# A change to a kernel

A Trainium2 kernel in Tile. Each change is traced through the code before it is run; then its result is given, and at the end why.

## The inputs

From the reference program:

~~~python
D_MODEL = 1024
BATCH = 1
SEQ = 512
DEPTH = 2
DEC_BATCH = 1
DEC_SEQ = 32
PAST_LEN = 512
CHUNK = 64
N_EVEN = (DEPTH + 1) // 2
N_ODD = DEPTH // 2
MIX_WIDTH = D_MODEL
SB_WIDTH = MIX_WIDTH // 2
SB_HEAD_DIM = 64
N_SB_HEADS = SB_WIDTH // SB_HEAD_DIM
SB_SCALE = SB_HEAD_DIM ** -0.5
Q_BLOCK = 128
D_RNN = MIX_WIDTH // 2
N_LRU_BLOCKS = 8
LRU_BLOCK = D_RNN // N_LRU_BLOCKS
CONV_W = 4
LRU_C = 8.0
IN_WIDTH = 3 * SB_WIDTH + 2 * D_RNN
POOL_WINDOWS = (2, 4, 8, 16)
N_POOL_GROUPS = len(POOL_WINDOWS)
POOL_GROUP = D_MODEL // N_POOL_GROUPS
POOL_BUF = max(POOL_WINDOWS) - 1
D_FF = -(-8 * D_MODEL // (3 * 256)) * 256
EPS = 1e-6
kernel_name = "stickbreak_rglru_pool_streaming_step"
_drawn_inputs = setup_inputs
def setup_inputs(seed: int = 0) -> dict:
    key = jax.random.key(seed)
    ks = jax.random.split(key, 32)
    def nrm(k, shape, scale=1.0):
        return jax.random.normal(k, shape, jnp.float32) * scale
    a0 = jax.random.uniform(ks[14], (N_EVEN, D_RNN), jnp.float32, minval=0.9, maxval=0.999) ** (1.0 / LRU_C)
    return {
        "x_prompt": nrm(ks[0], (BATCH, SEQ, D_MODEL)),
        "x_sample": nrm(ks[1], (DEC_BATCH, DEC_SEQ, D_MODEL)),
        "cache_sb_k": nrm(ks[2], (N_EVEN, DEC_BATCH, PAST_LEN, N_SB_HEADS, SB_HEAD_DIM)),
        "cache_sb_v": nrm(ks[3], (N_EVEN, DEC_BATCH, PAST_LEN, N_SB_HEADS, SB_HEAD_DIM)),
        "state_lru_h": nrm(ks[4], (N_EVEN, DEC_BATCH, D_RNN), 0.5),
        "state_lru_conv": nrm(ks[5], (N_EVEN, DEC_BATCH, CONV_W - 1, D_RNN)),
        "state_pool": nrm(ks[6], (N_ODD, DEC_BATCH, POOL_BUF, D_MODEL)),
        "hyb_w_in": nrm(ks[7], (N_EVEN, D_MODEL, IN_WIDTH), D_MODEL ** -0.5),
        "hyb_conv_w": nrm(ks[8], (N_EVEN, CONV_W, D_RNN), CONV_W ** -0.5),
        "hyb_conv_b": nrm(ks[9], (N_EVEN, D_RNN), 0.01),
        "hyb_rg_w": nrm(ks[10], (N_EVEN, N_LRU_BLOCKS, LRU_BLOCK, LRU_BLOCK), LRU_BLOCK ** -0.5),
        "hyb_rg_b": nrm(ks[11], (N_EVEN, D_RNN), 0.01),
        "hyb_ig_w": nrm(ks[12], (N_EVEN, N_LRU_BLOCKS, LRU_BLOCK, LRU_BLOCK), LRU_BLOCK ** -0.5),
        "hyb_ig_b": nrm(ks[13], (N_EVEN, D_RNN), 0.01),
        "hyb_lambda": jnp.log(a0) - jnp.log1p(-a0),
        "hyb_w_out": nrm(ks[15], (N_EVEN, MIX_WIDTH, D_MODEL), MIX_WIDTH ** -0.5),
        "pool_w": nrm(ks[16], (N_ODD, N_POOL_GROUPS, POOL_GROUP, POOL_GROUP), POOL_GROUP ** -0.5),
        "pool_scale": 1.0 + nrm(ks[17], (N_ODD, D_MODEL), 0.1),
        "norm_mix": 1.0 + nrm(ks[18], (DEPTH, D_MODEL), 0.1),
        "norm_ffn": 1.0 + nrm(ks[19], (DEPTH, D_MODEL), 0.1),
        "ffn_gate": nrm(ks[20], (DEPTH, D_MODEL, D_FF), D_MODEL ** -0.5),
        "ffn_up": nrm(ks[21], (DEPTH, D_MODEL, D_FF), D_MODEL ** -0.5),
        "ffn_down": nrm(ks[22], (DEPTH, D_FF, D_MODEL), D_FF ** -0.5),
        "norm_final": 1.0 + nrm(ks[23], (D_MODEL,), 0.1),
    }
def setup_inputs(seed=0):
    import zlib
    import numpy as np
    out = dict(_drawn_inputs(seed))
    spreads = {}
    factors = {'hyb_rg_b': 8.0, 'hyb_ig_b': 8.0}
    for name, (base, spread) in spreads.items():
        noise = np.random.default_rng([zlib.crc32(name.encode()), seed]).standard_normal(out[name].shape)
        drawn = base * np.exp(spread * noise) if base else spread * noise
        out[name] = __import__('jax').numpy.asarray(drawn.astype(out[name].dtype))
    for name, factor in factors.items():
        out[name] = (out[name] * factor).astype(out[name].dtype)
    return out
~~~

## The kernel

This version passes the check below. Parts that the changes do not touch are left out, as marked.

~~~python
import math
from contextlib import ExitStack
import concourse.bass as bass
import concourse.tile as tile
from concourse import mybir
from concourse.masks import make_identity
from concourse._compat import with_exitstack
F32 = mybir.dt.float32
F32R = mybir.dt.float32r
AF = mybir.ActivationFunctionType
ALU = mybir.AluOpType
P = 128
NS, NP = 32, 512
T = NS + NP
HN = T // 2
HALVES = ((0, slice(0, HN)), (1, slice(HN, T)))
LAST = (slice(0, NS + 256), slice(NS + 256, T))
D = 1024
KD = D // P
NH, DH = 8, 64
DR = 512
DFF = 2816
EPS = 1e-6
LT = 547
WINDOWS = (2, 4, 8, 16)
# ... lines 26 to 33 left out
):
    nc = tc.nc
    ve, ac, gp, pe = nc.vector, nc.scalar, nc.gpsimd, nc.tensor
    cst = ctx.enter_context(tc.tile_pool(name="cst", bufs=1))
    big = ctx.enter_context(tc.tile_pool(name="big", bufs=1))
    s2 = ctx.enter_context(tc.tile_pool(name="s2", bufs=2))
    psm = ctx.enter_context(tc.tile_pool(name="psm", bufs=2, space=bass.MemoryType.PSUM))
    pguard = tc.tile_pool(name="pacc", bufs=2, space=bass.MemoryType.PSUM, reuse_waits="tile")
    pacc = pguard.__enter__()
    def opened(name, side, bufs=1):
        guard = tc.tile_pool(name=name, bufs=bufs, side=side, reuse_waits="tile")
        return guard, guard.__enter__()
    lg, lp = opened("lp", "left")
    sl = ctx.enter_context(tc.tile_pool(name="sl", bufs=1, side="right"))
# ... lines 48 to 50 left out
    def nm(s):
        uid[0] += 1
        return f"{s}_{uid[0]}"
    def accp():
        return pacc.tile([P, 2, 512], F32, tag="acc", name=nm("acc"))
    def small(t="sm"):
        return psm.tile([P, 512], F32, tag=t, name=nm(t))
    turn = {"sA": 0, "sB": 0}
    def scr(t):
        i = turn[t] % 3 + 3 * (t == "sB")
        turn[t] += 1
        return sl.tile([P, 1024], F32, tag=f"w{i}", name=nm(t))
    rr = lambda ap: ap.bitcast(F32R)
    def half(ap):
        return ap.rearrange("p (a b) -> p a b", a=2)
    nosync = mybir.DependencyInfo(mybir.DependencyClass.NoSync, mybir.DependencyReason.DATA)
    phases = [[], []]
    def phase(table):
        ins = ac.preload_act_table_set(table).ins
        for p in phases[1]:
            tc.add_manual_dep(ins, p.name, nosync, reason="table")
        phases[0], phases[1] = [ins], []
    def act(*a, **k):
        i = ac.activation(*a, **k).ins
        for p in phases[0]:
            tc.add_manual_dep(i, p.name, nosync, reason="table")
        phases[1].append(i)
# ... lines 78 to 85 left out
    gvec = cst.tile([KD, P], F32, name="gvec")
    ac.dma_start(gvec, norm_mix[0].rearrange("(k p) -> k p", p=P))
    ident = cst.tile([P, P], F32, name="ident")
    make_identity(nc, ident)
    ones = cst.tile([P, P], F32, name="ones")
    gp.memset(ones, 1.0)
    eps = cst.tile([P, 1], F32, name="eps")
    gp.memset(eps, EPS)
    vec = cst.tile([96, P], F32, name="vec")
# ... lines 95 to 109 left out
    m01 = cst.tile([P, NS], F32, name="m01")
# ... lines 111 to 114 left out
    mone = cst.tile([P, NS], F32, name="mone")
    gp.tensor_scalar(mone, m01, -1.0, 1.0, op0=ALU.mult, op1=ALU.add)
    cols0 = cst.tile([P, KD], F32, name="cols0")
# ... lines 118 to 120 left out
    cols = cst.tile([P, 96], F32, name="cols")
    col = lambda i: cols[:, i : i + 1] if i >= KD else cols0[:, i : i + 1]
    def load_w(src, nk):
        raw = wp.tile([P, 8, P], F32, tag="raw", name=nm("raw"))
        nc.sync.dma_start(raw[:, :nk], src.rearrange("(k p) m -> p k m", p=P))
        hi = wp.tile([P, 8, P], F32R, tag="whi", name=nm("whi"))
        ac.activation(hi[:, :nk], raw[:, :nk], AF.Copy)
        lo = wp.tile([P, 8, P], F32R, tag="wlo", name=nm("wlo"))
        ve.tensor_tensor(lo[:, :nk], raw[:, :nk], hi[:, :nk].bitcast(F32), op=ALU.subtract)
        return hi, lo
    def mm3(ps, w, wi, xh, xl, first, last, parts):
        wh, wl = w
        seq = [(wh, xh), (wh, xl), (wl, xh)]
        for j, (a, b) in enumerate(seq):
            for h, s in parts:
                pe.matmul(ps[:, h, : s.stop - s.start], lhsT=a[:, wi, :], rhs=b[:, s],
                          start=first and j == 0, stop=last and j == 2)
    def gemm_steps(ps, src, xh, xl, order=None, parts=HALVES):
        n = src.shape[0] // P
        step = 8 if n == 8 else n // 2
        w = [None]
        def one(pos, j, i):
            if j == 0:
                w[0] = load_w(src[pos * P : (pos + step) * P, :], step)
            mm3(ps, w[0], i, xh[pos + i], xl[pos + i], pos + j == 0, pos + j == n - 1, parts)
        return [lambda a=(pos, j, i): one(*a)
                for pos in range(0, n, step) for j, i in enumerate(order or range(step))]
    def gemm(*a, **k):
        for f in gemm_steps(*a, **k):
            f()
    x = big.tile([P, KD, T], F32, name="x")
    def finish_rs(ss, parts):
        rt = s2.tile([P, 8], F32, tag="rt", name=nm("rt"), bufs=1)
        for r, c0, c1 in parts:
            act(rt[r, c0:c1], ss[r, c0:c1], AF.Sqrt, bias=eps[r], scale=1.0 / D)
            ve.reciprocal(rt[r, c0:c1], rt[r, c0:c1])
        return rt
    def spread(r, rt, ts):
        pb = small(), small()
        for t, s in enumerate(ts):
            n = s.stop - s.start
            o = pb[0][:, P * t : P * t + n] if t < 4 else pb[1][:, :n]
            pe.transpose(o, rt[:n, t : t + 1].to_broadcast([n, P]), ident[:n, :n])
        ac.activation(r[:, ts[0].start : ts[3].stop], pb[0], AF.Copy)
        ac.activation(r[:, ts[4]], pb[1][:, : ts[4].stop - ts[4].start], AF.Copy)
    class Norm:
        def __init__(self, gcol):
            self.gcol = gcol
            self.xh, self.xl = [], []
            self.acc = s2.tile([P, T + NS], F32, tag="nacc", name=nm("nacc"), bufs=1)[:, :T]
        def square(self, k):
            if k == 0:
                ac.activation(self.acc, x[:, k], AF.Square)
            else:
                t = s2.tile([P, T + NS], F32, tag="nsq", name=nm("nsq"), bufs=1)[:, :T]
                ac.activation(t, x[:, k], AF.Square)
                ve.tensor_add(self.acc, self.acc, t)
        def tiles(self, k):
            return [lp.tile([P, T], F32R, tag=f"x{p}{k}", name=nm("x" + p)) for p in "hl"]
        def split(self, k, f=None):
            g = col(self.gcol + k)
            h, l = self.tiles(k)
            (f or ac.activation)(h, x[:, k], AF.Copy, scale=g)
            ve.scalar_tensor_tensor(l, x[:, k], g, h.bitcast(F32), op0=ALU.mult, op1=ALU.subtract)
            self.xh.append(h)
            self.xl.append(l)
        def add(self, k):
            self.split(k)
            self.square(k)
        def rs_tok(self, parts):
            phase("sqrt_and_others")
            pr = small()
            sl = []
            for r0, c, a in parts:
                o = (slice(r0, r0 + a.shape[1]), c, c + 1)
                pe.matmul(pr[o[0], c : c + 1], lhsT=a, rhs=ones[:, 0:1], start=True, stop=True)
                sl.append(o)
            return finish_rs(pr, [(slice(0, P), 0, 4)] + sl[4:])
        def rs(self):
            r = self.r = s2.tile([P, T], F32, tag="rs", name=nm("rs"), bufs=1)
            ts = [slice(P * t, min(T, P * (t + 1))) for t in range(5)]
            rt = self.rs_tok([(0, t, self.acc[:, s]) for t, s in enumerate(ts)])
            return lambda: spread(r, rt, ts)
    class Norm2(Norm):
        def tiles(self, k):
            b = fb(k, "xs")
            return rr(b[:, :T]), rr(b[:, T:])
    class Forms(Norm):
        names = ("b11", "n1", "n2", "b21", "t3", "t4", "b22")
        def __init__(self, gcol, t0):
            super().__init__(gcol)
            self.f, self.d, self.t0 = {}, {}, t0
        def tmp(self, i):
            b = hp.tile([P, T], F32, tag=f"h{'hl'[i % 2]}{self.t0 + i // 2}", name=nm("tmp"))
            return b[:, :HN], b[:, HN:]
        def form(self, n):
            if n not in self.f:
                i = 2 * self.names.index(n)
                if i == 12:
                    b = fb(12, n)
                    b = b[:, :1088], b[:, 1088:]
                else:
                    b = fb(i, n), fb(i + 1, n)
                self.f[n] = [rr(t).rearrange("p (k c) -> p k c", k=4) for t in b]
            return self.f[n]
        def put(self, n, j, src, scale=None):
            h, l = [t[:, j] for t in self.form(n)]
            if scale is None:
                ac.activation(h, src, AF.Copy)
                ve.tensor_tensor(l, src, h.bitcast(F32), op=ALU.subtract)
            else:
                ac.activation(h, src, AF.Copy, scale=scale)
                ve.scalar_tensor_tensor(l, src, scale, h.bitcast(F32), op0=ALU.mult, op1=ALU.subtract)
# ... lines 234 to 239 left out
                d = self.d[j]
                self.put("b11", j, x0, g)
                ve.tensor_tensor(d, x0, x1, op=ALU.subtract)
                self.put("n1", j, d, g)
            else:
                d, g0 = self.d[j], col(self.gcol + j)
                (t, q), (r, _) = self.tmp(2 + 2 * (j % 3)), self.tmp(3 + 2 * (j % 3))
                ac.activation(t, x1, AF.Copy, scale=g)
                ve.scalar_tensor_tensor(q, d, g0, t, op0=ALU.mult, op1=ALU.add)
                self.put("n2", j, q, -1.0)
                self.put("b21", j, x0, g)
                ve.scalar_tensor_tensor(r, x[:, j, HN:], g0, t, op0=ALU.mult, op1=ALU.subtract)
                self.put("t3", j, r, -1.0)
                ve.scalar_tensor_tensor(q, x0, g, q, op0=ALU.mult, op1=ALU.subtract)
                self.put("t4", j, q, -1.0)
                self.put("b22", j, t)
            self.square(k)
    class LateForms(Forms):
        def block(self, k, h):
            j = k % 4
            if k >= 4 or not h:
                return [t[:, j] for t in self.form("b21" if k >= 4 and not h else "b22" if h else "b11")]
            if ("b12", j - j % 2) not in self.f:
                self.f["b12", j - j % 2] = [rr(t) for t in self.tmp2(4 + j // 2)]
            return [t[:, HN * (j % 2) : HN * (j % 2 + 1)] for t in self.f["b12", j - j % 2]]
        def tmp2(self, i):
            return [hp.tile([P, T], F32R if i > 3 else F32, tag=f"h{p}{i}", name=nm("tmp")) for p in "hl"]
        def add(self, k, at):
            gk, (j, i) = col(self.gcol + k), (k % 4, k % 4 // 2)
            bs = [(x[:, k, s], *self.block(k, h)) for h, s in HALVES]
            for src, h, _ in bs:
                ac.activation(h, src, AF.Copy, scale=gk)
            sq = self.acc if k == 0 else hp.tile([P, T], F32, tag=f"h{'hl'[k % 2]}0", name=nm("nsq"))
            ac.activation(sq, x[:, k], AF.Square)
            def low():
                for src, h, l in bs:
                    ve.scalar_tensor_tensor(l, src, gk, h.bitcast(F32), op0=ALU.mult, op1=ALU.subtract)
                if k:
                    ve.tensor_add(self.acc, self.acc, sq)
            if k == 0:
                two = lambda t: t.rearrange("p (j c) -> p j c", j=2)
                self.d, self.t, self.q = [[two(b) for b in self.tmp2(n)] for n in (2, 3, 1)]
            d, t = self.d[i][:, j % 2], self.t[i][:, j % 2]
            at(1, low)
            if k < 4:
                h, l = [b[:, j] for b in self.form("n1")]
                at(1, lambda: ve.tensor_tensor(d, x[:, k, :HN], x[:, k, HN:], op=ALU.subtract))
                at(2, lambda: ac.activation(h, d, AF.Copy, scale=gk))
                at(3, lambda: ve.scalar_tensor_tensor(l, d, gk, h.bitcast(F32), op0=ALU.mult, op1=ALU.subtract))
            else:
                at(1, lambda: ac.activation(t, x[:, k, HN:], AF.Copy, scale=gk))
        def sum(self, n, i, at):
            g = lambda k: col(self.gcol + k)
            d, t, q = [b[i] for b in (self.d, self.t, self.q)]
            o = d if n == "t3" else q
            h, l = [b[:, 2 * i : 2 * i + 2] for b in self.form(n)]
            def value():
                for j in range(2):
                    k = 2 * i + j
                    if n == "n2":
                        ve.scalar_tensor_tensor(q[:, j], d[:, j], g(k), t[:, j], op0=ALU.mult, op1=ALU.add)
                    elif n == "t3":
                        ve.scalar_tensor_tensor(d[:, j], x[:, k, HN:], g(k), t[:, j], op0=ALU.mult, op1=ALU.subtract)
                    else:
                        ve.scalar_tensor_tensor(q[:, j], x[:, 4 + k, :HN], g(4 + k), q[:, j], op0=ALU.mult, op1=ALU.subtract)
            at(0, value)
            at(1, lambda: ac.activation(h, o, AF.Copy, scale=-1.0))
            at(2, lambda: ve.scalar_tensor_tensor(l, o, -1.0, h.bitcast(F32), op0=ALU.mult, op1=ALU.subtract))
    warm = accp()
    for i in range(6):
        pe.matmul(warm[:, 0, :P], lhsT=ones, rhs=ones, start=True, stop=True)
    n0 = Norm(0)
    for t in range(4):
        for h in range(2):
            px = small(("sm", "z")[h])
            for k in range(4):
                pe.transpose(px[:, P * k : P * (k + 1)], xin[t][:, P * (4 * h + k) : P * (4 * h + k + 1)], ident)
            ve.tensor_copy(x[:, 4 * h : 4 * h + 4, NS + P * t : NS + P * (t + 1)], px.rearrange("p (k s) -> p k s", k=4))
    pxs = small()
    for k in range(KD):
        pe.transpose(pxs[:, NS * k : NS * (k + 1)], xsin[:NS, P * k : P * (k + 1)], ident[:NS, :NS])
    ve.tensor_copy(x[:, :, 0:NS], pxs[:, : NS * KD].rearrange("p (k s) -> p k s", k=KD))
    for k in range(KD):
# ... lines 323 to 327 left out
    ss = cst.tile([P, 8], F32, name="ss")
# ... lines 329 to 333 left out
    rs = s2.tile([P, T], F32, tag="rs", name="rs0", bufs=1)
    spread(rs, rt, [slice(NS + P * t, NS + P * (t + 1)) for t in range(4)] + [slice(0, NS)])
    rsv = half(rs)
    kcs = [lp.tile([P, 512], F32, tag=f"kc{i}", name=nm("kc")) for i in range(2)]
    bdr, bdi = [t.rearrange("p (c o) -> p c o", c=4) for t in kcs]
    for t, src in ((bdr, rg_w), (bdi, ig_w)):
        gp.memset(t, 0.0)
        wv = src[0].rearrange("(c two) i o -> two i c o", two=2)
        gp.dma_start(t[0:64, :, 0:64], wv[0])
        gp.dma_start(t[64:128, :, 64:128], wv[1])
    sp = cst.tile([P, 4], F32, name="sp")
    lq_ = cst.tile([P, 4], F32, name="lq_")
    ly = cst.tile([P, 4], F32, name="ly")
    ly2 = cst.tile([P, 4], F32, name="ly2")
# ... lines 348 to 362 left out
    spm4 = cst.tile([P, 4], F32, name="spm4")
    ve.tensor_scalar(spm4, sp, -4.0, None, op0=ALU.mult)
    sp2 = cst.tile([P, 4], F32, name="sp2")
    ve.tensor_scalar(sp2, sp, 2.0, None, op0=ALU.mult)
    gb = cst.tile([P, 8], F32, name="gb")
    ve.tensor_scalar(gb, cols[:, 68:76], 0.5, None, op0=ALU.mult)
    stt = cst.tile([P, 4, 8], F32, name="stt")
    H, lru = [], []
    for c in range(4):
        ps = accp()
        gemm(ps, W0[:, 1536 + P * c : 1536 + P * (c + 1)], n0.xh, n0.xl)
        U = scr("sA")
# ... lines 375 to 379 left out
        Y = scr("sB")
# ... lines 381 to 386 left out
        tr = hp.tile([P, 548], F32, tag=f"hh{4 + c}", name=nm("tr"))
        ti = hp.tile([P, 548], F32, tag=f"hl{c}", name=nm("ti"))
# ... lines 389 to 394 left out
        a = hp.tile([P, 548], F32, tag=f"hh{c}", name=nm("a"))
# ... lines 396 to 399 left out
    for c in range(4):
# ... lines 401 to 404 left out
        h = hp.tile([P, T], F32, tag=f"hl{4 + c}", name=nm("H"))
# ... lines 406 to 411 left out
    def states_out():
        pst = small()
        for c in range(4):
            pe.transpose(pst[:8, P * c : P * (c + 1)], stt[:, c, :], ident)
        sto = s2.tile([P, 512], F32, tag="wt", name="sto")
        ve.tensor_copy(sto[:8], pst[:8])
        gp.dma_start(h_p[0], sto[0:1])
        gp.dma_start(h_s[0], sto[1:2])
        gp.dma_start(c_p[0, 0], sto[2:5])
        gp.dma_start(c_s[0, 0], sto[5:8])
# ... lines 422 to 425 left out
    vc = [lp.tile([P, 512], F32, tag=f"vc{t}", name=nm("vc")) for t in range(4)]
# ... lines 427 to 429 left out
    def cached_k(p):
        pk = small()
        for t in range(4):
            o = 512 * (t % 2) + P * p
            pe.transpose(pk[:, P * t : P * (t + 1)], kraw[t // 2][:, o : o + P], ident)
        kc = lp.tile([P, 512], F32, tag=f"kc{p}", name=nm("kc"))
        ac.activation(kc, pk, AF.Copy)
        kcT.append(kc)
    mh = [hp.tile([P, T], F32R, tag=f"hh{p}", name=nm("mh")) for p in range(4)]
    ml = [hp.tile([P, T], F32R, tag=f"hl{p}", name=nm("ml")) for p in range(4)]
    vtm = lp.tile([P, 2048], F32, tag="vtm", name="vtm").rearrange("p (t c) -> p t c", t=4)
    vsm = lp.tile([NS, 512], F32, tag="vsm", name="vsm")
    qT, kT = [], []
    def stick(w, f):
        n = w.shape[1]
        r = f[:, ::-1]
        ve.tensor_tensor_scan(r, r, r, 1.0, op0=ALU.mult, op1=ALU.min)
        ve.tensor_mul(w[:, : n - 1], w[:, : n - 1], f[:, 1:n])
    def unit_z(p, i):
        N = P * (i + 1)
# ... lines 450 to 467 left out
    def unit_t(p, i, r):
        N = P * (i + 1)
        pw = small()
        for j in range(i + 1):
            pe.transpose(pw[:, P * j : P * (j + 1)], wts[p, i][:, r * N + P * j : r * N + P * (j + 1)], ident)
        wt = s2.tile([P, 512], F32, tag="wt", name=nm("wt"))
        ac.activation(wt[:, :N], pw[:, :N], AF.Copy)
        wts[p, i, r] = wt
    def unit_o(p, i):
        po = small()
        for r in range(2):
            for j in range(i + 1):
                pe.matmul(po[64 * r : 64 * r + 64, :P], lhsT=vtm[:, j, P * p + 64 * r : P * p + 64 * r + 64],
                          rhs=wts[p, i, r][:, P * j : P * (j + 1)], start=j == 0, stop=j == i)
        d = slice(NS + P * i, NS + P * (i + 1))
        ac.activation(mh[p][:, d], po[:, :P], AF.Copy)
        ve.tensor_tensor(ml[p][:, d], po[:, :P], mh[p][:, d].bitcast(F32), op=ALU.subtract)
    wts = {}
    def k_tok(p):
        pk = small()
        for t in range(4):
            pe.transpose(pk[:, P * t : P * (t + 1)], kT[p][:, NS + P * t : NS + P * (t + 1)], ident)
        ko = big.tile([P, 512], F32, tag="ko", name=nm("ko"))
        ac.activation(ko, pk, AF.Copy)
        nc.sync.dma_start(k_p[0, 0].rearrange("(t p) h d -> p t (h d)", p=P)[:, :, P * p : P * (p + 1)],
                          ko.rearrange("p (t c) -> p t c", t=4))
    def k_smp(p):
        pk = small()
        pe.transpose(pk[:NS, :P], kT[p][:, 0:NS], ident)
        ks = big.tile([P, 512], F32, tag="ko", name=nm("ks"))
        ac.activation(ks[:NS, :P], pk[:NS, :P], AF.Copy)
        nc.sync.dma_start(k_s[0, 0].rearrange("t h d -> t (h d)")[:, P * p : P * (p + 1)], ks[:NS, :P])
    def v_tok(p):
        pk = small()
        for t in range(4):
            pe.transpose(pk[:, P * t : P * (t + 1)], vT[p][:, NS + P * t : NS + P * (t + 1)], ident)
        ac.activation(vtm[:, :, P * p : P * (p + 1)], pk.rearrange("p (t c) -> p t c", t=4), AF.Copy)
    def v_smp(p):
        pk = small()
        pe.transpose(pk[:NS, :P], vT[p][:, 0:NS], ident)
        ac.activation(vsm[:, P * p : P * (p + 1)], pk[:NS, :P], AF.Copy)
    vT = []
    parts = {}
    def split_in(name, p, t):
        i = 4 if name == "q" else 6
        h = hp.tile([P, 512], F32R, tag=f"hh{i}", name=nm(name + "h"))
        l = hp.tile([P, 512], F32R, tag=f"hh{i + 1}", name=nm(name + "l"))
        ac.activation(h, t[:, NS:T], AF.Copy)
        ve.tensor_tensor(l, t[:, NS:T], h.bitcast(F32), op=ALU.subtract)
        parts[name, p] = h, l
    def qkv(p):
        pq, pk, pv = accp, accp, accp
        def q_out(ps):
            q = hp.tile([P, T], F32, tag=f"hh{8 + p}", name=nm("q"))
            ve.scalar_tensor_tensor(half(q[:, :T]), ps[:, :, :HN], DH ** -0.5, rsv, op0=ALU.mult, op1=ALU.mult)
            qT.append(q)
            split_in("q", p, q)
        def k_out(ps):
            k = hp.tile([P, T], F32, tag=f"hl{8 + p}", name=nm("k"))
            ve.tensor_mul(half(k[:, :T]), ps[:, :, :HN], rsv)
            kT.append(k)
            split_in("k", p, k)
        def v_out(ps):
            v = s2.tile([P, T], F32, tag=("nacc", "nsq")[p % 2], name=nm("v"), bufs=1)
            ve.tensor_mul(half(v[:, :T]), ps[:, :, :HN], rsv)
            vT.append(v)
        return [f for j, out in enumerate((q_out, k_out, v_out))
                for f in steps(W0[:, 512 * j + P * p : 512 * j + P * (p + 1)], n0.xh, n0.xl, out)]
    def steps(src, xh, xl, out, **k):
        ps = []
        def first(f):
            ps.append(accp())
            fs.extend(gemm_steps(ps[0], src, xh, xl, **k))
        fs = []
        def go(j):
            if j == 0:
                first(None)
            fs[j]()
            if j == KD - 1:
                out(ps[0])
        return [lambda j=j: go(j) for j in range(KD)]
    def v_out():
        nc.sync.dma_start(v_p[0, 0].rearrange("(t p) h d -> p t (h d)", p=P), vtm)
        nc.sync.dma_start(v_s[0, 0].rearrange("t h d -> t (h d)"), vsm)
    at = big.tile([P, P], F32, tag="at", name="at")
# ... lines 553 to 568 left out
    def sample_t(r, new):
        z = wts["s", r]
        pw = small()
        wt = s2.tile([P, 512], F32, tag="wt", name=nm("wt"))
        if new:
            pe.transpose(pw[:NS, :P], z[:, 512:T], ident)
            ac.activation(wt[:NS, :P], pw[:NS, :P], AF.Copy)
        else:
            for j in range(4):
                pe.transpose(pw[:, P * j : P * (j + 1)], z[:, P * j : P * (j + 1)], ident)
            ac.activation(wt, pw, AF.Copy)
        wts["s", r, new] = wt
    def sample_o(r):
        wt, wn = wts["s", r, 0], wts["s", r, 1]
        po = small()
        pov = po[:, :256]
        hv = lambda ap: ap.rearrange("t (p two d) -> t two p d", two=2, d=64)[:, r]
        for j in range(4):
            pe.matmul(pov, lhsT=wt[:, P * j : P * (j + 1)], rhs=hv(vc[j]), start=j == 0, stop=False)
        pe.matmul(pov, lhsT=wn[:NS, :P], rhs=hv(vsm), start=False, stop=True)
        for p in range(4):
            o = slice(32 * p, 32 * p + 32)
            ve.tensor_copy(at[o, 64 * r : 64 * r + 64], po[o, 64 * p : 64 * p + 64])
    def sample_out():
        pt = small()
        pe.transpose(pt[:, :P], at, ident)
        for p in range(4):
            ac.activation(mh[p][:, 0:NS], pt[:, NS * p : NS * (p + 1)], AF.Copy)
        for p in range(4):
            ve.tensor_tensor(ml[p][:, 0:NS], pt[:, NS * p : NS * (p + 1)], mh[p][:, 0:NS].bitcast(F32), op=ALU.subtract)
    def gate(c):
        def out(ps):
            g = hp.tile([P, T], F32, tag=f"hh{4 + c}", name=nm("G"))
            ve.tensor_mul(half(g), ps[:, :, :HN], rsv)
            t = s2.tile([P, T], F32, tag=("nacc", "nsq")[c % 2], name=nm("gt"), bufs=1)
            ac.activation(t, g, AF.Square, scale=0.044715 ** 0.5)
            ve.scalar_tensor_tensor(t, t, 1.0, g, op0=ALU.add, op1=ALU.mult)
            act(t, t, AF.Tanh, scale=(2.0 / math.pi) ** 0.5)
            ve.scalar_tensor_tensor(t, t, 1.0, g, op0=ALU.add, op1=ALU.mult)
            ve.scalar_tensor_tensor(t, t, 0.5, H[c], op0=ALU.mult, op1=ALU.mult)
            h = hp.tile([P, T], F32R, tag=f"hh{4 + c}", name=nm("mh"))
            l = hp.tile([P, T], F32R, tag=f"hl{4 + c}", name=nm("ml"))
            ac.activation(h, t, AF.Copy)
            ve.tensor_tensor(l, t, h.bitcast(F32), op=ALU.subtract)
            mh.append(h)
            ml.append(l)
        return steps(W0[:, 2048 + P * c : 2048 + P * (c + 1)], n0.xh, n0.xl, out)
    def add_x(ps, m):
        ve.tensor_add(half(x[:, m]), half(x[:, m]), ps[:, :, :HN])
    n1 = []
    def mix_out(m):
        def out(ps):
            add_x(ps, m)
            if m > 1:
                n1[0].add(m)
        return steps(w_out[0][:, P * m : P * (m + 1)], mh, ml, out, order=(4, 5, 6, 0, 1, 2, 7, 3))
# ... lines 625 to 649 left out
    lp2 = ctx.enter_context(tc.tile_pool(name="lp2", bufs=1, side="left", reuse_waits="tile"))
    def fb(i, n):
        return lp2.tile([P, 2176 if i == 12 else 1088], F32, tag=f"fb{i}", name=nm(n))
    spare, held = list(range(6)), {}
    def slot(n, dt=F32):
        i = spare.pop(0)
        t = (sl if i < 6 else sl2).tile([P, 1024], dt, tag=f"w{i}", name=nm(n))
        held[id(t)] = t, i
        return t
    def give(*ts):
        for t in ts:
            spare.append(held.pop(id(t))[1])
    v = lambda ap: ap.rearrange("p (u k m) -> p u k m", u=2, k=4)
    PAIRS = DFF // P // 2
    class Steps:
        def __init__(self):
            self.now, self.todo = 0, []
        def later(self, n, f):
            self.todo.append((self.now + n, f))
        def tick(self, sup=None):
            self.now += 1
            due = [t for t in self.todo if t[0] <= self.now]
            self.todo = [t for t in self.todo if t[0] > self.now]
            for _, f in due:
                f()
            if sup:
                sup.ahead()
        def flush(self):
            while self.todo:
                self.tick()
    beat = Steps()
    class Supply:
        def __init__(self, l, plain=False):
            self.l, self.raw, self.w, self.start = l, {}, {}, None
            self.ops = []
            for fp in range(PAIRS):
                self.base = 22 * fp - (6 if plain else 8) * bool(fp)
                (self.pair if fp or not plain else self.plain)(fp)
            self.base += 22
            self.rows(PAIRS, ((-15, -9), (-14, -8), (-12, -6), (-11, -4)))
            self.ops.sort(key=lambda o: o[0])
        def due(self, fp):
            k = (fp - 1) // 2
            fs = [f for f in (4 * k - 2, 4 * k - 1, 4 * k + 1, 4 * k) if f >= 0]
            return fs if fp else [], (0, 1) if fp == PAIRS else (1 - fp % 2,)
        def rows(self, fp, at):
            fs, hs = self.due(fp)
            for (t0, t1), (f, h) in zip(at, [(f, h) for h in hs for f in fs[::2]]):
                r = ffn_down[self.l][P * (f // 2 * 2) : P * (f // 2 * 2 + 2), 512 * h : 512 * (h + 1)]
                r = r.rearrange("(i p) c -> p i c", p=P)
                self.load(t0, (f // 2, h), lambda t, r=r: nc.sync.dma_start(t.rearrange("p (i c) -> p i c", i=2), r))
                self.split(t1, (f // 2, h), (f // 2, h))
        def row(self, f, h):
            return [t.rearrange("p (i c) -> p i c", i=2)[:, f % 2] for t in self.need((f // 2, h))]
        def op(self, at, cost, f):
            self.ops.append((self.base + at, cost, f))
        def load(self, at, n, f):
            def go():
                self.raw[n] = slot(f"r{n[0]}")
                f(self.raw[n])
            self.op(at, 1, go)
        def split(self, at, n, *drop):
            def go():
                hi, lo, raw = slot(f"h{n[0]}", F32R), slot(f"l{n[0]}", F32R), self.raw[n]
                ac.activation(hi, raw, AF.Copy)
                ve.tensor_tensor(lo, raw, hi.bitcast(F32), op=ALU.subtract)
                self.w[n] = hi, lo
                give(*[self.raw.pop(d) for d in drop])
            self.op(at, 2, go)
        def blocks(self, at, n, *which):
            def go(t):
                for b, (f, kh) in enumerate(which):
                    for u, src in enumerate((ffn_gate, ffn_up)):
                        w = src[self.l][512 * kh : 512 * (kh + 1), P * f : P * (f + 1)].rearrange("(k p) m -> p k m", p=P)
                        if b:
                            gp.dma_start(v(t)[:, u], w, accum_op=ALU.add)
                        else:
                            nc.sync.dma_start(v(t)[:, u], w)
            self.load(at, n, go)
        def add(self, at, n, a, b, *drop):
            def go():
                t = self.raw[n] = slot(f"r{n[0]}")
                ve.tensor_add(t, self.raw[a], self.raw[b])
                give(*[self.raw.pop(d) for d in drop])
            self.op(at, 1, go)
        def pair(self, fp):
            n = lambda s: (s, fp)
            f0, f1 = 2 * fp, 2 * fp + 1
            self.blocks(-19, n("t1"), (f1, 0), (f1, 1))
            self.blocks(-17, n("a11"), (f0, 0))
            self.split(-11, n("a11"))
            self.split(-9, n("t1"))
            self.add(-8, n("t2"), n("t1"), n("a11"), n("t1"), n("a11"))
            self.blocks(-6, n("t3"), (f1, 0), (f0, 0))
            self.rows(fp, ((-4, 2), (-3, 3)))
            self.split(0, n("t2"))
            self.blocks(0, n("a12"), (f0, 1))
            self.blocks(2, n("a22"), (f1, 1))
            self.split(4, n("t3"), n("t3"))
# ... lines 749 to 751 left out
            self.split(10, n("t4"), n("t4"))
        def plain(self, fp):
            for j, (t0, t1) in enumerate(((-20, -12), (-18, -10), (-9, -5), (-8, -4))):
                n = f"a{j // 2 + 1}{j % 2 + 1}", fp
                self.blocks(t0, n, (2 * fp + j // 2, j % 2))
                self.split(t1, n, n)
        def ahead(self):
            if self.start is None:
                self.start = beat.now
            while self.ops and self.ops[0][0] <= beat.now - self.start and len(spare) >= self.ops[0][1]:
                self.ops.pop(0)[2]()
        def need(self, n):
            while n not in self.w:
                self.ops.pop(0)[2]()
            return self.w[n]
        def done(self, n):
            give(*self.w.pop(n))
    supply = Supply(0)
    supply.need(("t1", 0))
    n1.append(Forms(16, 8))
    n1[0].add(0)
# ... lines 773 to 778 left out
    hp = ctx.enter_context(tc.tile_pool(name="hp2", bufs=1, side="right", reuse_waits="tile"))
    sc = ctx.enter_context(tc.tile_pool(name="sc2", bufs=2, side="right", reuse_waits="tile"))
    sl2 = ctx.enter_context(tc.tile_pool(name="sl2", bufs=1, side="right", reuse_waits="tile"))
    spare += range(6, 17)
    pone = ctx.enter_context(tc.tile_pool(name="pone", bufs=4, space=bass.MemoryType.PSUM, reuse_waits="tile"))
    def one(n):
        return pone.tile([P, 512], F32, tag="one", name=nm(n))
    ORDER = (("a11", "b11"), ("t1", "n1"), ("t2", "n2"), ("t3", "t3"), ("a12", "b21"), ("a22", "t4"), ("t4", "b22"))
    def hidden(n, t, f, hid):
        a, b = [hp.tile([P, T], F32R, tag=f"h{p}{f % 6}", name=nm("h" + p)) for p in "hl"]
        def low():
            ve.tensor_tensor(b, t, a.bitcast(F32), op=ALU.subtract)
            hid[f] = a, b
        beat.later(n, lambda: ac.activation(a, t, AF.Copy))
        beat.later(n + 1, low)
    def plain(sup, nin, hid):
        s, out = [sc.tile([P, 2 * T], F32, tag=t, bufs=1, name=nm(t)).rearrange("p (f c) -> p f c", f=2) for t in "su"]
        acc = {}
        def mm(i, us, k, bank=None):
            for u in us:
                n = f"a{i + 1}{k // 4 + 1}", 0
                wh, wl = [v(w)[:, u, k % 4] for w in sup.need(n)]
                for h in range(2):
                    if k == 0:
                        acc[i, u, h] = bank()[:, :HN]
                    bh, bl = nin.block(k, h)
                    for j, (a, b) in enumerate(((wh, bh), (wh, bl), (wl, bh))):
                        pe.matmul(acc[i, u, h], lhsT=a, rhs=b, start=k == 0 and j == 0, stop=k == KD - 1 and j == 2,
                                  skip_group_check=True)
            if k % 4 == 3 and us[-1]:
                sup.done(n)
        def gate_out(i):
            for h, c in HALVES:
                ve.tensor_mul(s[:, i, c], acc[i, 0, h], nin.r[:, c])
            beat.later(1, lambda: act(s[:, i], s[:, i], AF.Silu))
            beat.later(2, lambda: ve.tensor_mul(s[:, i], s[:, i], nin.r))
        def up_out(i):
            for h, c in HALVES:
                ve.tensor_mul(out[:, i, c], acc[i, 1, h], s[:, i, c])
            hidden(1, out[:, i], i, hid)
        return mm, gate_out, up_out
    def strassen(sup, nin, fp, hid):
        st = {}
        def product(i, u):
            if i == 0 and u == 0:
                st["s"], st["u"] = [sc.tile([P, 2 * T], F32, tag=t, bufs=1, name=nm(t)).rearrange("p (f c) -> p f c", f=2) for t in "su"]
            if i == 0:
                st["abc", u] = [sc.tile([P, HN], F32, tag=t, name=nm(t)) for t in "abc"]
            bank = "XZXXYXZ"[i]
            first = i in (0, 1, 4)
            if first:
                st[bank, u] = (small("z") if bank == "Z" else one("xy"))[:, :HN]
            o = st[bank, u]
            a, b = ORDER[i]
# ... lines 833 to 836 left out
            for n, (lt, r) in enumerate(mms):
                pe.matmul(o, lhsT=lt, rhs=r, start=first and n == 0, stop=n == 11, skip_group_check=True)
            if u:
                sup.done((a, fp))
# ... lines 841 to 843 left out
            def gate(j):
                ve.tensor_mul(s[:, j, h1], s[:, j, h1], nin.r[:, h1])
                beat.later(1, lambda: act(s[:, j], s[:, j], AF.Silu))
                beat.later(2 if j else 1, lambda: ve.tensor_mul(s[:, j], s[:, j], nin.r))
            if i == 0:
                ac.activation(pa, o, AF.Copy)
            elif i == 2:
                ac.activation(pb, o, AF.Copy)
            elif i == 3:
                ac.activation(pc, o, AF.Copy)
                Z = st["Z", u]
                beat.later(1, lambda: ve.scalar_tensor_tensor(out[:, 1, h1], Z, -1.0, pc, op0=ALU.mult, op1=ALU.subtract))
            elif i == 4:
                ve.tensor_tensor(out[:, 0, h0], o, pa, op=ALU.add)
                if not u:
                    beat.later(1, lambda: ve.tensor_mul(s[:, 0, h0], s[:, 0, h0], nin.r[:, h0]))
            elif i == 5 and u == 0:
                ve.scalar_tensor_tensor(s[:, 1, h0], o, -1.0, nin.r[:, h0], op0=ALU.mult, op1=ALU.mult)
                gate(1)
            elif i == 5:
                def up():
                    ve.scalar_tensor_tensor(out[:, 1, h0], o, -1.0, s[:, 1, h0], op0=ALU.mult, op1=ALU.mult)
                    ve.tensor_mul(out[:, 1, h1], out[:, 1, h1], s[:, 1, h1])
                beat.later(1, up)
                hidden(2, out[:, 1], 2 * fp + 1, hid)
            elif i == 6 and u == 0:
                ve.tensor_tensor(s[:, 0, h1], o, pb, op=ALU.add)
                gate(0)
            elif i == 6:
                ve.tensor_tensor(out[:, 0, h1], o, pb, op=ALU.add)
                beat.later(1, lambda: ve.tensor_mul(out[:, 0], out[:, 0], s[:, 0]))
                hidden(1, out[:, 0], 2 * fp, hid)
        return [lambda i=i, u=u: product(i, u) for i in range(7) for u in range(2)]
    def ffn(sup, nin, after=None, mid={}, last=None, first=None):
        hid = {} if first is None else first
        def down(fp):
            fs, hs = sup.due(fp)
# ... lines 881 to 897 left out
        def last_down():
            fs, _ = sup.due(PAIRS)
            groups = [(0, 1)] + [(m,) for m in range(2, KD)]
            for ms in groups:
                ps = {(m, h): one("ps")[:, :HN] for m in ms for h in range(2)}
                for i, f in enumerate(fs):
                    for (m, h), o in ps.items():
# ... lines 905 to 914 left out
                for m in ms:
                    beat.later(1, lambda m=m: after(m))
            beat.flush()
            for h in range(2):
                for f in fs[::2]:
                    sup.done((f // 2, h))
        for fp in range(PAIRS):
            if fp or first is None:
                prods, sums = strassen(sup, nin, fp, hid), down(fp)
                for n, f in enumerate(prods):
                    if (fp, n) in mid:
                        mid[fp, n]()
                    f()
                    few = len(sup.due(fp)[0]) < 4
# ... lines 929 to 933 left out
        beat.flush()
        if after:
            last_down()
        return hid
    BW = HN - NS - P
    NL = 512 - P - 3 * BW
    TS = [(NS, P)] + [(NS + P - 15 + BW * t, P) for t in range(3)] + [(T - NL - 15, NL + 15), (0, NS)]
    bm = hp.tile([P, 4 * BW], F32, name="bm").rearrange("p (g c) -> p g c", g=4)
    bf = hp.tile([P, 512], F32, name="bf").rearrange("p (g c) -> p g c", g=4)
    bl = big.tile([P, 512], F32, tag="ko", name="bl")[:, : 4 * (NL + NS)].rearrange("p (g c) -> p g c", g=4)
    def band(o, win, off):
        n = o.shape[1]
        gp.affine_select(o, o, pattern=[[1, n]], compare_op=ALU.is_ge, fill=0.0, base=off, channel_multiplier=-1)
        gp.affine_select(o, o, pattern=[[-1, n]], compare_op=ALU.is_ge, fill=0.0, base=win - 1 - off, channel_multiplier=1)
    eye = big.tile([P, P], F32, name="eye")[:, :BW]
    eyl = cst.tile([P, NL], F32, name="eyl")[: NL + 15]
# ... lines 950 to 977 left out
    def pool_load():
        wb = fb(8, "pw"), fb(9, "pw")
        pw = pool["w"] = [wb[g // 2][:, 512 * (g % 2) : 512 * (g % 2 + 1)] for g in range(4)]
        for g in range(4):
            gp.dma_start(pw[g].rearrange("p (k c) -> p k c", k=2), pool_w[0, g].rearrange("(k p) c -> p k c", p=P))
        pool["hraw"] = s2.tile([P, 512], F32, tag="wt", name="hraw")
        gp.dma_start(pool["hraw"][:120, :P], st_pool[0, 0].rearrange("t (k p) -> (t k) p", p=P))
    hist = big.tile([P, P], F32, tag="at", name="hist")[:, :120].rearrange("p (k t) -> p k t", k=KD)
# ... lines 986 to 1016 left out
    def scales(n):
        n.out = n.rs()
        phase("silu_and_others")
    ET = mybir.EngineType
    queues = {ET.PE, ET.DVE, ET.Activation, ET.SP}
    with tc.manual_schedule(engines=queues):
        ffn(supply, n1[0], after0, {(0, 3): lambda: scales(n1[0]), (0, 7): lambda: n1[0].out(), **{(2 * g + 2, 4): lambda g=g: bands(g) for g in range(4)},
                                    (PAIRS - 1, 7): pool_load,
                                    (PAIRS - 1, 12): lambda: pool_hist(0)}, lambda: [pool_hist(i) for i in (1, 2)])
# ... lines 1026 to 1028 left out
    na30 = cst.tile([P, 30], F32, name="na30")
    pst = cst.tile([P, KD, 30], F32, name="pst")
# ... lines 1031 to 1036 left out
    def pool_in(pi, t, i):
        c, n = TS[t]
        for k in range(4 * i, 4 * i + 4):
            o = pi[:n, 256 * (k // 2 % 2) : 256 * (k // 2 % 2 + 1)]
            hi, lo = pwh[:, 256 * k : 256 * (k + 1)], pwl[k // 2][:, 256 * (k % 2) : 256 * (k % 2 + 1)]
            for j, (l, r) in enumerate(((n2.xh[k], hi), (n2.xl[k], hi), (n2.xh[k], lo))):
                pe.matmul(o, lhsT=l[:, c : c + n], rhs=r, start=k % 2 == 0 and j == 0, stop=k % 2 == 1 and j == 2)
    def pool_mid(pi, t, i, eng):
        n = TS[t][1]
        o = (pts[i] if t == 5 else ptm[t][:, 512 * i : 512 * (i + 1)])[:n]
        if eng:
            ve.tensor_scalar(o, pi[:n], rt[:n, t : t + 1], None, op0=ALU.mult)
        else:
            ac.activation(o, pi[:n], AF.Copy, scale=rt[:n, t : t + 1])
    def pool_state(hf):
        pq = one("pq")
        for k in range(4):
            pe.transpose(pq[:30, P * k : P * (k + 1)], pst[:, 4 * hf + k, :], ident)
        so = s2.tile([P, 512], F32, tag="wt", name=nm("so"))
        ac.activation(so[:30], pq[:30], AF.Copy, scale=rt[:30, 6:7])
        gp.dma_start(pl_s[0, 0][:, 512 * hf : 512 * (hf + 1)], so[0:15])
        gp.dma_start(pl_p[0, 0][:, 512 * hf : 512 * (hf + 1)], so[15:30])
    n3 = LateForms(16 + 8, 0)
    todo = {}
    def after(n, f):
        todo.setdefault(step[0] + n, []).append(f)
    def due():
        step[0] += 1
        for f in todo.pop(step[0], []):
            f()
    step = [0]
    def pool_out(m):
        g, i = m // 2, m // 4
        c = slice(P * m, P * (m + 1))
        ci = slice(P * (m % 4), P * (m % 4 + 1))
        pa, pb = small("z"), small()
        for o, l, r in (
            (pa[:, NS : NS + P], ptm[0][:, c], bf[:, g]),
            (pa[:, NS + P : HN], ptm[1][:, c], bm[:, g]),
            (pb[:, :BW], ptm[2][:, c], bm[:, g]),
            (pb[:, BW : 2 * BW], ptm[3][:, c], bm[:, g]),
            (pa[:, :NS], pts[i][:47, ci], bl[:47, g, NL:]),
            (pb[:, 2 * BW : HN], ptm[4][: NL + 15, c], bl[: NL + 15, g, :NL]),
        ):
            pe.matmul(o, lhsT=l, rhs=r, start=True, stop=True)
        for h, pp in enumerate((pa, pb)):
            xs = x[:, m, h * HN : (h + 1) * HN]
            ve.scalar_tensor_tensor(xs, pp[:, :HN], col(40 + m), xs, op0=ALU.mult, op1=ALU.add)
        due()
        n3.add(m, after)
    with tc.manual_schedule(engines=queues):
        supply = Supply(1, plain=True)
        for _ in range(2):
            supply.ops.pop(0)[2]()
        banks = {}
        def into(t, i):
            banks[t, i] = (small if t == 0 and not i else lambda: small("z") if t < 3 and not i else one("pi"))()
            pool_in(banks[t, i], t, i)
        def mid(*ts):
            for n, (t, i) in enumerate(ts):
                pool_mid(banks[t, i], t, i, n % 2)
        supply.need(("a12", 0))
        for _ in range(2):
            supply.ops.pop(0)[2]()
        for t in range(6):
            into(t, 0)
        rt = n2.rs_tok([(0, j, a2[:, c : c + n]) for j, (c, n) in enumerate(TS)] + [(0, 6, na30)])
        into(0, 1)
        mid(*[(t, 0) for t in range(6)])
        supply.need(("a21", 0))
        into(1, 1)
        into(2, 1)
        mid((0, 1), (1, 1))
        supply.need(("a22", 0))
        for m in range(KD):
            pool_out(m)
            if m < 3:
                into(m + 3, 1)
                mid((m + 2, 1))
                if m:
                    pool_state(m - 1)
            elif m == 3:
                mid((5, 1))
                first = {}
                mm, gate_out, up_out = plain(supply, n3, first)
            else:
                beat.tick(supply)
                mm(0, (0, 1), m - 4, lambda: one("f0"))
        give(*ptm, *ptb)
        n3.sum("n2", 0, lambda n, f: after(n + 1, f))
        n3.sum("n2", 1, lambda n, f: after(n + 3, f))
        for i, n in enumerate(("t3", "t3", "t4", "t4")):
            n3.sum(n, i % 2, lambda n, f, i=i: after((5, 6, 11, 13)[i] + n, f))
        after(6, lambda: gate_out(0))
        after(10, lambda: gate_out(1))
        after(9, lambda: up_out(0))
        for m in range(12):
            if m == 2:
                scales(n3)
            if m == 4:
                n3.out()
            due()
            beat.tick(supply)
            if m < 4:
                mm(0, (0, 1), 4 + m, lambda: one("f0"))
            else:
                for k in range(2 * m - 8, 2 * m - 6):
                    mm(1, (k // 8,), k % 8, small if k > 7 else lambda: small("z"))
        beat.later(1, lambda: up_out(1))
        for n in sorted(todo):
            for f in todo[n]:
                beat.later(n - step[0], f)
    TT = [(slice(0, NS), y_s[0])] + [(slice(NS + P * t, NS + P * (t + 1)), y_p[0][P * t : P * (t + 1)]) for t in range(4)]
    def final(sup, hid):
        fs, _ = sup.due(PAIRS)
        grow = fb(0, "grow")[:, :D]
        gp.dma_start(grow, norm_final.rearrange("(o d) -> o d", o=1).to_broadcast([P, D]))
        fss = cst.tile([P, 16], F32, name="fss")
        fin = {}
        def begin(t):
            s, _ = TT[t]
            n = s.stop - s.start
            if t in (0, 3):
                fin[t] = small(), small()
            else:
                fin[t] = one("fa"), one("fb")
            for m in range(KD):
                pe.matmul(fin[t][m // 4][:n, P * (m % 4) : P * (m % 4 + 1)], lhsT=x[:, m, s], rhs=ident, is_transpose=True,
                          start=m % 4 == 0, stop=False, skip_group_check=True)
        def add(t, fs, stop):
            s, _ = TT[t]
            n = s.stop - s.start
            for h in range(2):
                for i, f in enumerate(fs):
                    (wh, wl), (a, b) = sup.row(f, h), hid[f]
                    for j, (lt, r) in enumerate(((a, wh), (b, wh), (a, wl))):
                        pe.matmul(fin[t][h][:n], lhsT=lt[:, s], rhs=r, start=False,
                                  stop=stop and i == len(fs) - 1 and j == 2, skip_group_check=True)
        def out(t):
            s, dst = TT[t]
            n = s.stop - s.start
            y = slot("y")
            q = fss[:n, 3 * t : 3 * t + 3]
            for h in range(2):
                ac.activation(y[:n, 512 * h : 512 * (h + 1)], fin[t][h][:n], AF.Square, accum_out=q[:, h : h + 1])
            ve.tensor_add(q[:, 2:3], q[:, 0:1], q[:, 1:2])
            act(q[:, 2:3], q[:, 2:3], AF.Sqrt, bias=eps[:n], scale=1.0 / D)
            ve.reciprocal(q[:, 2:3], q[:, 2:3])
            for h in range(2):
                c = slice(512 * h, 512 * (h + 1))
                ve.scalar_tensor_tensor(y[:n, c], fin[t][h][:n], q[:, 2:3], grow[:n, c], op0=ALU.mult, op1=ALU.mult)
                (ac if h else nc.sync).dma_start(dst[:, c], y[:n, c])
            give(y)
# ... lines 1190 to 1200 left out
    with tc.manual_schedule(engines=queues):
        final(supply, ffn(supply, n3, first=first))
_INS = [
    "x_prompt", "x_sample", "cache_sb_k", "cache_sb_v", "state_lru_h", "state_lru_conv", "state_pool",
# ... lines 1205 to 1207 left out
_OUTS = [
# ... lines 1209 to 1214 left out
def kernel(**inputs):
# ... lines 1216 to 1222 left out
    for name in _INS:
        a = _np.ascontiguousarray(inputs[name])
        arrays[f"in_{name}_dram"] = a
        args.append(nc.dram_tensor(f"in_{name}_dram", a.shape, _mybir.dt.from_np(a.dtype), kind="ExternalInput").ap())
    for i, (shape, dtype) in enumerate(_OUTS):
        dt = _mybir.dt.from_np(_np.dtype(dtype))
        args.append(nc.dram_tensor(f"out_{i}_dram", shape, dt, kind="ExternalOutput").ap())
# ... lines 1230 to 1234 left out
~~~

## The check

Each version is built for the chip and then run in the instruction-level simulator with its race detector on. The run must end, and the outputs must be finite and agree with the reference within bounds. A version can fail by a data race, a semaphore race, a deadlock, NaN or inf, wrong values, a read of memory that it has not written, or a refusal by the build. The simulator fills memory that was never written with NaN and refuses most reads of bytes that still belong to an earlier tile. Tile gives a tile its slot at its first write; tiles of one tag take their slots in the order in which the code first writes them, while other ready work may be reordered; a deadlock over slots is found when the kernel is built. The race detector takes semaphore waits and drains, with what follows from them, as order. Queue order serves between TensorE's matmuls and transposes, except in the row-tile case below; on another engine it does not order a compute instruction's write after an earlier compute instruction's read, whatever the distance. It also counts as data races, when nothing orders them, two engines on one PSUM bank and 32-partition quadrant, reads included; two matmuls from different row tiles of one tiling mode into one bank and quadrant; and two Pool instructions in which different Q7 cores both read or both write the same 16 partitions, the cores being counted from each operand's start partition. A wait on an engine's compute instruction covers its earlier compute instructions. Most reads of SBUF or PSUM bytes last written under another tensor's name are refused, padding included.

## Change 1, to the kernel above

~~~diff
--- before.py
+++ after.py
@@ -1102,7 +1102,7 @@
             into(t, 0)
         rt = n2.rs_tok([(0, j, a2[:, c : c + n]) for j, (c, n) in enumerate(TS)] + [(0, 6, na30)])
         into(0, 1)
-        mid(*[(t, 0) for t in range(6)])
+        mid(*[(t, 0) for t in (3, 4, 0, 1, 2, 5)])
         supply.need(("a21", 0))
         into(1, 1)
         into(2, 1)
@@ -1115,32 +1115,32 @@
                 mid((m + 2, 1))
                 if m:
                     pool_state(m - 1)
-            elif m == 3:
-                mid((5, 1))
-                first = {}
-                mm, gate_out, up_out = plain(supply, n3, first)
             else:
+                if m == 3:
+                    mid((5, 1))
+                    first = {}
+                    mm, gate_out, up_out = plain(supply, n3, first)
                 beat.tick(supply)
-                mm(0, (0, 1), m - 4, lambda: one("f0"))
+                mm(0, (0, 1), m - 3, lambda: one("f0"))
         give(*ptm, *ptb)
         n3.sum("n2", 0, lambda n, f: after(n + 1, f))
         n3.sum("n2", 1, lambda n, f: after(n + 3, f))
         for i, n in enumerate(("t3", "t3", "t4", "t4")):
             n3.sum(n, i % 2, lambda n, f, i=i: after((5, 6, 11, 13)[i] + n, f))
         after(6, lambda: gate_out(0))
-        after(10, lambda: gate_out(1))
+        after(9, lambda: gate_out(1))
         after(9, lambda: up_out(0))
-        for m in range(12):
+        for m in range(11):
             if m == 2:
                 scales(n3)
             if m == 4:
                 n3.out()
             due()
             beat.tick(supply)
-            if m < 4:
-                mm(0, (0, 1), 4 + m, lambda: one("f0"))
+            if m < 3:
+                mm(0, (0, 1), 5 + m, lambda: one("f0"))
             else:
-                for k in range(2 * m - 8, 2 * m - 6):
+                for k in range(2 * m - 6, 2 * m - 4):
                     mm(1, (k // 8,), k % 8, small if k > 7 else lambda: small("z"))
         beat.later(1, lambda: up_out(1))
         for n in sorted(todo):
~~~

### Trace

1. The diff, hunk by hunk.
 - `mid(...)` at bank group 0 takes the order 3, 4, 0, 1, 2, 5. It touches the PSUM banks of `into(t, 0)`, `rt` columns and `ptm`/`pts`.
 - At `m == 3` the pool loop now also runs `beat.tick(supply)` and `mm(0, (0, 1), 0)`. The index is `m - 3`, so the four `one("f0")` banks are taken one trip earlier.
 - `gate_out(1)` moves from `after(10)` to `after(9)`.
 - The second loop has 11 trips, not 12. `mm(0)` runs k = 5 to 7 for m < 3, and `mm(1)` uses `range(2 * m - 6, 2 * m - 4)`. The final `step[0]` changes, and so do the delays in `beat.later(n - step[0], f)`.

2. The `mid` order. `pool_mid` picks its engine by `n % 2`, so t = 3, 0, 2 go to ScalarE and 4, 1, 5 to VectorE. Each call reads its own `rt[:n, t : t + 1]`, and `finish_rs` has written those columns before. Both engines may read PSUM and write SBUF, and the scalar is a [P, 1] operand. Is any bank read before it is filled? No: `for t in range(6): into(t, 0)` precedes it.

3. Tag "one", four slots, in first-write order: (3,0), (4,0), (5,0), (0,1), (1,1), (2,1), (3,1), (4,1), pq, (5,1), pq, then four f0. The fifth, (1,1), needs one earlier release, and all six `mid((t, 0))` stand before it in code. At m = 3 the last four holders are (4,1), pq, (5,1) and pq. Their readers are `mid((4, 1))` at m = 2, the two `so` copies, and `mid((5, 1))`, which the new branch issues just before `mm`. The f0 writes therefore wait only on earlier instructions.

4. Operands of `mm(0)`. Is a low half read before it is written? `pool_out(k)` sets step k + 1, and its `low` is put at step k + 2.
 - m = 3, k = 0: low ran at step 2, and step is now 4.
 - m = 7, k = 4: low ran at step 6, and step is now 8.
 - Second loop, m = 2, k = 7: low is due at step 9, which ran at m = 0.
 Every operand of `nin.block(k, h)` has its writer earlier in code.

5. Coverage. `mm(0)` gets k = 0 to 4 in the pool loop and 5, 6, 7 after it, so eight in all. `mm(1)` at m = 3 gets 0, 1, at m = 7 gets 8, 9, and at m = 10 gets 14, 15, so sixteen. `start` and `stop` still meet k = 0 and k = 7.

6. Gates. Before the second loop `step[0]` is 8, so trip m has step 9 + m. `gate_out(0)` runs at step 14, m = 5, after `n3.out()` at m = 4 filled `nin.r`. `gate_out(1)` runs at step 17, m = 8. Its `acc[1, 0, h]` closed at m = 6 with k = 7. Its Silu comes in the tick of m = 8, and the product with `nin.r` in that of m = 9. `up_out(1)` follows the loop, so `s[:, 1]` is complete by then.

7. Leftover callbacks. Eleven calls of `due()` end with step 19, where the old twelve ended with 20. `n3.sum("t4", 0)` has offset 11: value at 19, `ac.activation` at 20, low at 21. `n3.sum("t4", 1)` has offset 13: value at 21, activation at 22, low at 23. With N as `beat.now` after the loop, `beat.later(n - step[0], f)` puts the last low, step 23, at N + 4. Before the change it was N + 3.

8. Does that shift meet the new tile of `up_out(1)`? `beat.later(1, lambda: up_out(1))` still runs at N + 1. There `hidden(1, out[:, i], i, hid)` with i = 1 sees `beat.now` = N + 1. So `ac.activation(a, t, AF.Copy)` falls at N + 2, and `low`, which writes `b`, at N + 3.

9. The slots of those tiles. `hidden` uses `tag=f"h{p}{f % 6}"`, so f = 1 gives `a` tag hh1 and `b` tag hl1, in `hp2` with bufs=1. `LateForms.add` sets `self.d, self.t, self.q` from `tmp2(n)` for n in (2, 3, 1). So `self.q[0]` holds hh1 and `self.q[1]` holds hl1. In `sum("t4", ...)`, `o` is `q`, and the low reads it: `ve.scalar_tensor_tensor(l, o, -1.0, ...)`.

10. hh1 first. The last read of `q[0]` is step 21, hence N + 2, the tick in which `a` is first written. `due` keeps list order, and the leftover callbacks entered `todo` before `hidden`'s, so the read is issued first. This slot closes.

11. hl1. The last reads of `q[1]` are the activation at step 22 (N + 3) and the VectorE low at step 23 (N + 4). The first write of `b` is `ve.tensor_tensor(b, t, a.bitcast(F32), op=ALU.subtract)` at N + 3. In the old schedule both VectorE instructions fell in N + 3, and list order put the read first. Now the write of the new hl1 tile stands one tick ahead of the last read of the old one.

12. What the machine does with that. The second loop and the following ffn are under `tc.manual_schedule(engines=queues)`, and `queues` contains `ET.DVE`, so VectorE keeps code order. The write of `b` must wait for the release of `q[1]`, which depends on all its accessors, the N + 4 low among them. That low stands behind the write on VectorE's queue, and the Trainium skill's PSUM page says VectorE queues are strict FIFO. The write waits for a read that cannot pass it. Could a flush reorder them? `flush` only calls `tick`, so the tick numbers hold. The ffn lines that call the ticks are partly left out, but they cannot alter the relative order of N + 3 and N + 4.

13. Remaining place: is t4 ready for its product? In `ORDER` it is index 5, products 10 and 11, and the printed lines do not place the ticks between products. The cycle of step 12 does not rest on this.

14. Forecast. Banks, counts and operand order hold. The shortened loop delays the t4 low past the reuse of hl1 by `hid[1]`, a one-queue cycle over a slot that is certain on this manual schedule. The build should report a deadlock before any value is compared.

Verdict before the run: it deadlocks (chance of passing: 4 in 100).

### Result

The version deadlocked.

~~~text
DeadlockException: Deadlock detected!
Tile grow_1736_12194 (needed by I-12195, InstDMACopy from kernel.py::1153) is waiting for a slot of tag 'fb0' of pool 'lp2' (bufs=1); all of that tag's slots are held by b11_1130_7902.
Tile hl_1214_8420 (needed by I-8465, InstTensorTensor from kernel.py::790) is waiting for a slot of tag 'hl1' of pool 'hp2' (bufs=1); all of that tag's slots are held by tmp_1139_7914.
Tile rt3_1251_8666 (needed by I-8667, InstDMACopy from kernel.py::727) is waiting for a slot of tag 'w8' of pool 'sl2' (bufs=1); all of that tag's slots are held by ht3_1228_8504.
If the tiles on a line above must be live at the same time, raise bufs= for their tag or give some of them another tag.
  line 1230, in kernel: with _tile.TileContext(nc, schedule_with_timeline_sim=True) as tc:
~~~

## Trying a fix

Steps 7 to 12 found it: `tmp_1139_7914` is `q[1]` in `hl1`, and waiting `hl_1214_8420` is the `b` of `hidden` with f = 1. Eleven trips put offset 13's last low at N + 4, behind that write at N + 3. The repair can finish this read first; offset 12 restores N + 3.

~~~diff
--- before.py
+++ after.py
@@ -1127,5 +1127,5 @@
         n3.sum("n2", 1, lambda n, f: after(n + 3, f))
         for i, n in enumerate(("t3", "t3", "t4", "t4")):
-            n3.sum(n, i % 2, lambda n, f, i=i: after((5, 6, 11, 13)[i] + n, f))
+            n3.sum(n, i % 2, lambda n, f, i=i: after((5, 6, 11, 12)[i] + n, f))
         after(6, lambda: gate_out(0))
         after(9, lambda: gate_out(1))
~~~

The second t4 half now has its value at step 20, activation at 21 and low at 22, so N + 1, N + 2 and N + 3. Leftover callbacks enter the list before those of `hidden`, so both last reads of `hl1` precede its new write. The earlier value overwrites `q[1]` only after the n2 low of step 13. No tile or bank is added. The remaining risk is another slot cycle in left-out lines, hidden by this one. Chance of passing: 88 in 100.

The patched version passed the check.

The run confirms that offset 12 with eleven trips builds and agrees with the reference; the patched version was not run on a chip. The patch cures the fault: the last VectorE read of `q[1]` is again issued before the tile that reuses its slot is written. It gives up no line of the change. Putting `up_out(1)` one tick later would be another place to mend; no run tested that.

## Why change 1 failed

A slot comes free only after all accessors of its old tile, and a manually scheduled queue keeps code order, so on one queue every use of the old tile, here its last read, has to be issued before the write that reuses the slot. Before the change the twelfth trip ended the steps at 20, which put both instructions in one tick, and list order alone kept the read first.

On a chip. The build stops while the instructions are being ordered, so no program exists and nothing reaches a chip.

The trace in hindsight. Steps 7, 8, 9, 11 and 12 decided the case and hold. Step 11's distance recounts as 8 + 13 + 2 = 23 and 23 − 19 = 4, against 3 for the write. Step 10 rightly clears hh1, since step 21 gives N + 2 with the read listed first. Step 12 relies on ticks that stand partly in left-out ffn lines; the message bears its reading out. Step 13's question about product timing is not answered by the message; the patched version, which passed, leaves the first t4 sum as it was and brings the second one step forward.

To carry over. When a loop that drives delayed callbacks is shortened, recompute in ticks where each leftover callback lands, and for every tag whose slots are reused under a manual schedule check that no queue holds the first write of the new tile ahead of a use of the tile whose slot it needs, and that waits across several queues close no cycle either.
